# A change to a kernel

A Trainium2 kernel in raw Bass. Each change is traced through the code before it is run; then its result is given, and at the end why.

## The inputs

From the reference program:

~~~python
D_MODEL = 1024
BATCH = 1
SEQ = 256
DEPTH = 1
CHUNK = 64
PLE_DIM = 256
EPS = 1e-6
D_SGU = 1024
SGU_BLOCK = 128
SGU_HEADS = 8
SGU_HEAD_DIM = D_SGU // SGU_HEADS
D_CONV = 1024
CONV_WIDTH = 31
D_POOL = 1024
POOL_WINDOWS = (2, 4, 8, 16)
POOL_GROUPS = len(POOL_WINDOWS)
POOL_GROUP_DIM = D_POOL // POOL_GROUPS
N_BRANCH = 3
D_IN = 2 * D_SGU + 2 * D_CONV + D_POOL + N_BRANCH * D_MODEL
SPLITS = (2 * D_SGU, 2 * D_SGU + 2 * D_CONV, 2 * D_SGU + 2 * D_CONV + D_POOL)
D_FF = -(-8 * D_MODEL // (3 * 256)) * 256
DEPTH_2 = 2
N_MIXERS = 2
N_RET_LAYERS = (DEPTH_2 + 1) // 2
N_MLA_LAYERS = DEPTH_2 // 2
DN_ALPHA = (2.0 * DEPTH_2) ** 0.25
DN_BETA = (8.0 * DEPTH_2) ** -0.25
LN_EPS = 1e-5
ROPE_BASE = 10000.0
RET_HEADS = 4
RET_DK = D_MODEL // RET_HEADS
RET_DV = 2 * RET_DK
RET_HK = RET_HEADS * RET_DK
RET_HV = RET_HEADS * RET_DV
RET_IN = 2 * RET_HK + 2 * RET_HV
RET_CHUNK = 128
MLA_HEADS = 8
MLA_NOPE = 128
MLA_ROPE = 64
MLA_VDIM = 128
MLA_Q_RANK = 384
def setup_inputs(seed=0):
    out = dict(first_inputs(seed))
    for name, value in second_inputs(seed + 1).items():
        if name != "x":
            out[name + "_2"] = value
    return out
def setup_inputs(seed=0):
    import zlib
    import numpy as np
    out = dict(_drawn_inputs(seed))
    spreads = {}
    factors = {'g_sgu_v': 3.093,
     'b_sgu_v': 7.964,
     'b_dw': 3.241,
     'b_conv_ln': 7.104,
     'ret_gn_g_2': 8.0,
     'ret_gn_b_2': 8.0,
     'mla_q_norm_2': 8.0,
     'mla_kv_norm_2': 8.0,
     'peer_u_2': 2.939}
    for name, (base, spread) in spreads.items():
        noise = np.random.default_rng([zlib.crc32(name.encode()), seed]).standard_normal(out[name].shape)
        drawn = base * np.exp(spread * noise) if base else spread * noise
        out[name] = __import__('jax').numpy.asarray(drawn.astype(out[name].dtype))
    for name, factor in factors.items():
        out[name] = (out[name] * factor).astype(out[name].dtype)
    return out
~~~

## The kernel

This version passes the check below. Parts that the changes do not touch are left out, as marked.

~~~python
import math
from contextlib import ExitStack, contextmanager
import concourse.bass as bass
from concourse import mybir
FP32 = mybir.dt.float32
I32 = mybir.dt.int32
U32 = mybir.dt.uint32
ALU = mybir.AluOpType
ACT = mybir.ActivationFunctionType
AX = mybir.AxisListType
P = 128
D = 1024
S = 256
KT = D // P
TT = S // P
EPS = 1e-6
LN_EPS = 1e-5
# ... lines 18 to 27 left out
HEADS, TOPK, NKEYS = 8, 16, 128
# ... lines 29 to 35 left out
EARLY = 4
# ... lines 37 to 53 left out
TILES = 16
# ... lines 55 to 67 left out
MIXER_OUT = len(SEVEN_UNITS)
SEVEN_UNITS += [(first_block("w_out"), STEPS, 512)]
FFN_IN = len(SEVEN_UNITS)
# ... lines 71 to 88 left out
class Chain:
    def __init__(self, eng, sem, plain=None):
        self.eng, self.sem, self.n, self.i, self.per, self.plain = eng, sem, 0, None, 0, plain
    def enter(self, i, per):
        self.i, self.per, self.at = i, per, self.n
# ... lines 94 to 96 left out
    def link(self, ins):
        self.n += 1
        ins.then_inc(self.sem, 1)
        self.eng.wait_ge(self.sem, self.n if self.i is None else self.n + self.i * self.per)
# ... lines 101 to 103 left out
    def wait_back(self, back):
        n = self.n - back
        self.eng.wait_ge(self.sem, n if self.i is None else n + self.i * self.per)
    def link_alone(self, ins):
        self.link(ins)
        if self.i is not None:
            self.eng.sem_inc(self.plain, 1)
class Turns:
# ... lines 112 to 115 left out
        self.i, self.at, self.per = i, self.n, per
# ... lines 117 to 119 left out
    def wait(self, sem, count):
        if self.i is None:
            if count > 0:
                self.eng.wait_ge(sem, count)
        else:
            self.eng.wait_ge(sem, count + self.i)
    def bank(self):
        return self.banks[self.n % BANKS]
    def wait_full(self):
        self.wait(self.full[self.n % BANKS], self.n // BANKS + 1)
    def wait_full_alone(self):
        self.wait_full()
        if self.i is not None:
            self.eng.sem_inc(self.plain, 1)
    def wait_free(self):
        self.wait(self.free[self.n % BANKS], self.n // BANKS)
    def wait_stored(self, use):
        self.wait(self.free[use % BANKS], use // BANKS + 1)
    def release(self, ins):
        ins.then_inc(self.free[self.n % BANKS], 1)
        self.n += 1
    def filled(self, ins):
        ins.then_inc(self.full[self.n % BANKS], 1)
        self.n += 1
# ... lines 144 to 151 left out
def build(nc, stream, first_heads, ret_out_held, keys, cols, rows, x_cm, p_cm, sgu_wt, rcnt_in, positions, decay, uv0, uv1, out):
    ctx = ExitStack()
    with ctx:
        def sb(name, shape, dt=FP32):
            return ctx.enter_context(nc.sbuf_tensor(name, shape, dt))
        def sem(name):
            return ctx.enter_context(nc.semaphore(name))
# ... lines 159 to 161 left out
        IDENT = sb("ident", [P, P])
        ALPHA_I = sb("alpha_ident", [P, P])
        ONES = sb("ones", [P, P])
        X0 = sb("x0", [P, KT, S])
        X1 = sb("x1", [P, KT, S])
        SC = sb("scratch", [P, KT, S])
        QW = sb("first_query_weights", [P, 2, TILES, P])
# ... lines 169 to 229 left out
        QP = X0[:, 0:4, :]
        KRM = [X0[:, 4 + 2 * q:6 + 2 * q, P:2 * P] for q in range(2)]
# ... lines 232 to 234 left out
        SCO = region(64, 2 * HEADS * TT, NKEYS)
# ... lines 236 to 238 left out
        HTM = region(101, TT, D)
# ... lines 240 to 246 left out
        W3 = sb("third_query_weights", [P, TILES, P])
        W4 = sb("fourth_query_weights", [P, TILES, P])
# ... lines 249 to 262 left out
        NM = sb("minus_top", [P, 1])
        UNREAD = sb("unread", [P, 1])
        EX = sb("exp_top", [P, 2, TOPK])
        ES = sb("exp_sum", [P, 2])
        GT = sb("gate", [P, 2, TOPK])
        HD = sb("dots", [P, RING])
        BN = sb("bn_parts", [P, 2, 6])
        MV = sb("mean_var", [P, 2])
        RT = sb("rstd_tokens", [P, 1])
        MX = sb("score_max", [P, MLA_HEADS, 2])
        SU = sb("prob_sum", [P, MLA_HEADS, 2])
        RF = sb("rstd_ffn", [P, TT])
        RY = sb("rstd_heads", [P, 2 * RET_HEADS])
        SQ = sb("ffn_square_sums", [P, 2, TT])
# ... lines 277 to 279 left out
        AUX = [psum(f"aux{i}") for i in range(4)]
        SEVEN = {1: ACC[0], 6: ACC[1], 2: ACC[2], 7: ACC[3], 5: AUX[0], 4: AUX[1], 3: AUX[2]}
        TURNED = [AUX[3], AUX[2], ACC[1], ACC[3]]
        PAIR = [AUX[g] for g in (0, 1, 2, 3, 2, 3, 0, 1)]
# ... lines 284 to 286 left out
        def seven_sums(unit, j):
            w = SEVEN_UNITS[unit][2]
            t = QW[:, (SEVEN_STEP0[unit] + j) % 2, :, :].rearrange("p a b -> p (a b)")
# ... lines 290 to 294 left out
        def col(name, k=0, n=1):
            return CO[:, COL[name] + k:COL[name] + k + n]
# ... lines 297 to 329 left out
        projected = sem("projected")
        tokens_ready, tokens_gained = sem("tokens_ready"), sem("tokens_gained")
        turned_act, turned_dve = sem("turned_act"), sem("turned_dve")
# ... lines 333 to 347 left out
        y_ready, yn_ready = sem("y_ready"), sem("yn_ready")
        mla_scored, mla_max, mla_exp, mla_prob = sem("mla_scored"), sem("mla_max"), sem("mla_exp"), sem("mla_prob")
        mla_turned, mla_probs_cm = sem("mla_turned"), sem("mla_probs_cm")
        waits_passed = sem("waits_passed")
        rows_left = sem("rows_left")
        half_projected, half_weighed = sem("half_projected"), sem("half_weighed")
        resident_loaded = [sem(f"resident_loaded{j}") for j in range(RESIDENT)]
        keys_loaded = sem("keys_loaded")
        rotated, packed_even, packed_odd = sem("rotated"), sem("packed_even"), sem("packed_odd")
        head_scored = sem("head_scored")
        idx_ready = sem("idx_ready")
        top_ready = sem("top_ready")
# ... lines 360 to 369 left out
        def _(sp):
            for j in (0, 2):
                sp.dma_start(X0[:, 2 * j:2 * j + 2, :], x_cm[:, 2 * j:2 * j + 2, :]).then_inc(x_loaded[j], 16)
# ... lines 373 to 375 left out
            def load_last_head(layer):
                sp.dma_start(LAST_HEAD[layer], first_heads[2 * EARLY + RESIDENT * layer + 3]).then_inc(resident_loaded[3], 16)
# ... lines 378 to 386 left out
            sp.wait_ge(projected, 1)
# ... lines 388 to 397 left out
            for tt in range(TT):
                for c in range(2):
                    sp.wait_ge(tokens_normed, 2 * TT + 2 * tt + c + 1)
                    sp.dma_start(out[0, tt * P:(tt + 1) * P, c * 512:(c + 1) * 512],
                                 HTM[:, tt, c * 512:(c + 1) * 512]).then_inc(stored, 16)
            sp.wait_ge(stored, 16 * 2 * TT)
        @block.tensor
        def _(pe):
# ... lines 406 to 422 left out
            def seven_step(unit, j, x, split, x_there=None, split_there=None, bank_there=None, aux_there=None, between=None):
# ... lines 424 to 435 left out
                early = unit in (MIXER_OUT, FFN_IN) and j == 0
# ... lines 437 to 680 left out
            for e in range(RET_HEADS):
                if e:
                    pe.wait_ge(banks_read, 7 * (RET_G + 1) + 4 + e)
                for mt in range(TT):
                    for d in range(2):
                        last = nc.tensor.matmul(AUX[(e + 3) % 4][:, mt * S:(mt + 1) * S],
# ... lines 687 to 695 left out
            def weigh(e):
# ... lines 697 to 700 left out
                for nt in range(TT):
                    for mt in range(TT):
                        last = nc.tensor.matmul(AUX[2 * (e % 2) + nt][:, :],
# ... lines 704 to 706 left out
            def turn(e):
                pe.wait_ge(yn_ready, 2 * (e + 1))
                for c in range(4):
                    if c % 2 == 0:
                        ring.wait_free()
                    for nt in range(TT):
                        at = (c % 2) * S + nt * P
                        last = nc.tensor.transpose(ring.bank()[:, at:at + P], YN[:, 2 * e + nt, c * P:(c + 1) * P],
                                                   IDENT[:, :])
                    if c % 2:
                        ring.filled(last)
            def project(x, kt, c, k, tt, b0, stop=False, start=None):
# ... lines 719 to 728 left out
                return nc.tensor.matmul(AUX[2 * tt + c][:, :], of, w,
                                        start=(k == 0) if start is None else start, stop=stop)
            def add_residual(c, tt, stop):
                for j in range(4):
                    last = nc.tensor.matmul(AUX[2 * tt + c][:, j * P:(j + 1) * P],
                                            X1[:, 4 * c + j, tt * P:(tt + 1) * P], ALPHA_I[:, :], start=False, stop=stop and j == 3)
                return last
            weigh(0)
            weigh(1)
            turn(0)
            weigh(2)
            turn(1)
# ... lines 741 to 759 left out
            add_residual(0, 0, True).then_inc(half_projected, 1)
            for k in range(12, 16):
                project(YG, 16, 1, k, 0, out0)
            add_residual(1, 0, True).then_inc(projected, 1)
            def key_scores(head, tiles=(0, 1)):
                ring.wait_free()
                for j, tt in enumerate(tiles):
                    for c in range(2):
                        at = (2 * j + c) * NKEYS
                        last = nc.tensor.matmul(ring.bank()[:, at:at + NKEYS],
# ... lines 770 to 786 stand in the diff
                    for k in range(KT):
                        if c == 0:
                            ready(k)
                        last = nc.tensor.matmul(ring.bank()[:, c * P:(c + 1) * P], early_weights(0)[:, 2 * k + c, :],
                                                X0[:, k, 0:P], start=(k == 0), stop=(k == KT - 1))
                ring.filled(last)
            def early_step(head, tt, k):
                if k == 0:
                    ring.wait_free()
                last = nc.tensor.matmul(ring.bank()[:, 0:2 * P], X0[:, k, tt * P:(tt + 1) * P],
                                        early_weights(head)[:, 2 * k:2 * k + 2, :].rearrange("p a b -> p (a b)"),
                                        start=(k == 0), stop=(k == KT - 1))
                if k == KT - 1:
                    ring.filled(last)
            def turn_queries():
                ring.wait_stored(ring.n - 1)
                ring.wait_free()
                for c in range(2):
                    last = nc.tensor.transpose(ring.bank()[:, c * P:(c + 1) * P], QTM[:, c * P:(c + 1) * P], IDENT[:, :])
                ring.filled(last)
            def peer(layer, x, kt, b0, left, attention=None):
                uses = ring.n
                left, opened = list(left), set()
                def some(count):
                    for _ in range(min(count, len(left))):
# ... lines 812 to 817 left out
                        elif not left:
                            last.then_inc(projected, 1)
                        elif k % 4 == 3 and left:
                            last.then_inc(w_free[(b0 + (c * KT + k % KT) // 4) % SLOTS], 1)
                if layer:
                    score_head, score_pair, turn_probs, weigh_values = attention
                    score_pair(4)
# ... lines 825 to 842 stand in the diff
                    score_pair(7)
                    turn_probs(4)
                else:
                    some(4)
# ... lines 847 to 849 left out
                    some(1)
                turn_queries()
                if layer:
# ... lines 853 to 859 stand in the diff
                    weigh_values(4)
                    weigh_values(5)
                    turn_probs(7)
# ... lines 863 to 869 left out
                def own_residual(tt, c):
                    nc.tensor.matmul(AUX[2 * tt + c][:, :], ALPHA_I[:, :], HTM[:, tt, c * 512:(c + 1) * 512],
                                     start=(tt == 1), stop=False)
                def early_steps(head, tt, *steps):
                    if tt == 0 and steps[0] == 0:
                        pe.wait_ge((third_loaded, fourth_loaded)[head - 2], 16 * (layer + 1))
                    for k in steps:
                        early_step(head, tt, k)
                def query_steps(head, tt, j):
                    if j == 0:
                        ring.wait_free()
                    if tt == 0 and j == 0:
                        pe.wait_ge(resident_loaded[head - EARLY], 16 * (layer + 1))
                    w = RESIDENT_W[head - EARLY] if head < HEADS - 1 else LAST_HEAD[layer]
                    for step in range(4 * j, 4 * j + 4):
                        c, k = divmod(step, KT)
                        last = nc.tensor.matmul(ring.bank()[:, c * P:(c + 1) * P], w[:, step, :], X0[:, k, tt * P:(tt + 1) * P],
                                                start=(k == 0), stop=(k == KT - 1))
                    if j == 3:
                        ring.filled(last)
# ... lines 890 to 893 left out
                def scores_of(head, tt):
                    ring.wait_stored(marks[tt])
                    key_scores(head, (tt,))
                def beside_first(u, s):
                    if u == 0:
# ... lines 899 to 903 left out
                        elif s == 5:
                            turn_marked(0)
                        elif s == 6:
# ... lines 907 to 914 stand in the diff
                    elif u == 1 and s == 0:
                        turn_marked(0)
                    elif u == 1 and s == 2:
# ... lines 918 to 922 left out
                    if 2 <= u <= 5 and s == 1:
                        scores_of(u + 2, 0)
                    if 1 <= u <= 4 and s >= 12:
# ... lines 926 to 933 stand in the diff
                            ring.wait_stored(marks["tokens"] - 1)
                            ring.wait_stored(marks["tokens"])
                        query_steps(4, 1, s - 8)
# ... lines 937 to 965 left out
            def weigh_slot(layer, tt, n, count, closes=False):
                pe.wait_ge(diag_ready, count)
# ... lines 968 to 970 left out
                for c in range(2):
                    last = nc.tensor.matmul(AUX[2 * tt + c][:, :], DG[:, slot, :],
# ... lines 973 to 977 left out
            def spread_rows(q):
# ... lines 979 to 984 left out
                ring.filled(last)
            def experts(layer, beside_first, beside_second):
                base = layer * (PEER_SLOTS + 1) + 1
                for u in range(HEADS):
                    for s in range(TOPK):
                        weigh_slot(layer, 0, u * TOPK + s, base + u * TOPK + s + 1, u == HEADS - 1 and s == TOPK - 1)
# ... lines 991 to 1108 left out
            add_residual(0, 0, True).then_inc(half_projected, 1)
            add_residual(1, 0, True).then_inc(projected, 1)
# ... lines 1111 to 1114 left out
        def _(pool):
            chain = Chain(pool, pool_chain)
# ... lines 1117 to 1129 left out
            pool.sem_inc(iota_ready, 1)
            def split(x, dst, j):
# ... lines 1132 to 1137 left out
                nc.gpsimd.tensor_tensor(s4, a12, s2, ALU.subtract).then_inc(split_pool, 1)
# ... lines 1139 to 1144 left out
            pool.sem_inc(sgu_w_ready, 1)
# ... lines 1146 to 1148 left out
            for g in range(len(WINDOWS)):
# ... lines 1150 to 1160 left out
                if g == 3:
                    pool.sem_inc(pooled_ready, 1)
# ... lines 1163 to 1171 left out
            def merge(u, tt, c, read):
# ... lines 1173 to 1176 left out
                if u:
                    link(nc.gpsimd.tensor_tensor(BRANCHES[0][:, q, :], BRANCHES[0][:, q, :], BRANCHES[u][:, q, :], ALU.add))
                    pool.sem_inc(part_merged, 1)
# ... lines 1180 to 1199 left out
            for layer in range(2):
# ... lines 1201 to 1210 left out
                def gathers(i):
                    opening, closing = isinstance(i, int) and i < HEADS // 2, isinstance(i, int) and i >= HEADS // 2
                    for par in range(2):
                        for s in range(TOPK):
# ... lines 1215 to 1227 left out
                            elif layer and at == 6:
                                bank, uses = heads_full[0]
                                pool.wait_ge(acc_full[bank], uses)
                            if at == LATE_ROW[layer]:
                                pool.wait_ge(projected, TT * (layer + 1))
                            if at == LAST_ROW:
                                pool.wait_ge(head_scored, (2 * HEADS - 1) * (layer + 1))
                            if s % 8 == 0 or n == 1:
                                pool.wait_ge(idx_ready, layer * 5 * UNITS // 2 + (4 if par else 1) + (s if s < 2 else 1 if par else 2) + i * 5)
                            if not isinstance(i, int):
                                pool.sem_inc(waits_passed, 1)
# ... lines 1239 to 1251 left out
        def _(act):
            chain = Chain(act, act_chain)
# ... lines 1254 to 1257 left out
            for j in (1, 3):
                act.dma_start(X0[:, 2 * j:2 * j + 2, :], x_cm[:, 2 * j:2 * j + 2, :]).then_inc(x_loaded[j], 16)
# ... lines 1260 to 1351 left out
            for s in range(4):
                act.wait_ge(mix_added, s + 1)
                nc.scalar.activation(X1[:, 2 * s, :], X0[:, 2 * s, :], ACT.Copy, scale=col("g_ffn_pre", 2 * s))
                nc.scalar.activation(X1[:, 2 * s + 1, :], X0[:, 2 * s + 1, :], ACT.Copy,
                                     scale=col("g_ffn_pre", 2 * s + 1)).then_inc(x_scaled, 1)
# ... lines 1357 to 1359 left out
            def store_f(unit, half):
                act.wait_ge(f_turned, 2 * unit + half + 1)
                k = 4 * unit + 2 * half
                nc.scalar.activation(F[:, k:k + 2, :], halves(AUX[3]), ACT.Copy).then_inc(f_stored, 1)
# ... lines 1364 to 1392 left out
            act.dma_start(W3[:, :, :], first_heads[2]).then_inc(third_loaded, 16)
            act.dma_start(W4[:, :, :], first_heads[3]).then_inc(fourth_loaded, 16)
# ... lines 1395 to 1416 left out
            for head in range(2):
                act.dma_start(QW[:, head, :, :], first_heads[head]).then_inc(early_loaded, 16)
            def store_head(e):
# ... lines 1420 to 1426 left out
                act.sem_inc(heads_gated, 1)
# ... lines 1428 to 1443 left out
            def load_resident(layer, j):
                act.dma_start(RESIDENT_W[j], first_heads[2 * EARLY + RESIDENT * layer + j]).then_inc(resident_loaded[j], 16)
# ... lines 1446 to 1457 left out
            def store_heads(tt, j):
                ring.wait_full()
                to = X0 if tt else OM
                ring.release(nc.scalar.activation(to[:, 4 * j:4 * j + 4, tt * P:(tt + 1) * P],
                                                  ring.bank()[:, :].rearrange("p (e t) -> p e t", t=P), ACT.Copy))
            def peer(layer):
                def store_early(head, tt):
                    ring.wait_full_alone()
                    ring.release(nc.scalar.activation(QTM, ring.bank()[:, 0:2 * P], ACT.Copy))
                def store_turned(head, tt):
                    ring.wait_full_alone()
                    ring.release(nc.scalar.activation(QT[:, :, tt * P:(tt + 1) * P],
                                                      ring.bank()[:, 0:2 * P].rearrange("p (c t) -> p c t", c=2), ACT.Copy))
                def store_tile_scores(head, tt):
                    ring.wait_full()
                    ring.release(nc.scalar.activation(
                        SCO[:, 2 * HEADS * tt + 2 * head:2 * HEADS * tt + 2 * head + 2, :],
                        ring.bank()[:, 0:2 * P].rearrange("p (c n) -> p c n", c=2), ACT.Copy))
                    ring.wait_stored(ring.n - 1)
                    act.sem_inc(head_scored, 1)
                def store_tokens(tt, half):
                    ring.wait_full_alone()
                    ring.release(nc.scalar.activation(X0[:, 4 * half:4 * half + 4, tt * P:(tt + 1) * P],
# ... lines 1481 to 1486 left out
                def slot_weights(unit, s, i):
# ... lines 1488 to 1490 left out
                    link(nc.scalar.activation(DG[:, slot, :], IDENT[:, :], ACT.Gelu, scale=HD[:, slot:slot + 1]))
                    if s == 0:
                        act.wait_ge(gates_ready, step(units0 + unit + 1, 2))
                    nc.scalar.activation(DG[:, slot, :], DG[:, slot, :], ACT.Copy,
# ... lines 1495 to 1510 stand in the diff
                ring.n += 1
                if layer:
                    store_probs(4)
# ... lines 1514 to 1536 left out
                for unit in range(HEADS):
                    for s in range(0 if unit else FIRST, TOPK):
# ... lines 1539 to 1559 left out
                        if unit == 3:
                            if s == 2:
                                root(RT)
# ... lines 1563 to 1567 left out
                        elif unit in (4, 5):
                            head = 2 * unit - 8
# ... lines 1570 to 1601 left out
                        elif layer and unit == 7 and s in (5, 7, 9, 11):
# ... lines 1603 to 1607 left out
                            act.sem_inc(rows_spread, 1)
# ... lines 1609 to 1624 left out
                if layer == 0:
                    for head in range(2):
                        act.dma_start(QW[:, head, :, :], first_heads[EARLY + head]).then_inc(early_loaded, 16)
                    act.dma_start(RO[:, :, :], rows[5:7].partition_broadcast(P)).then_inc(rows_loaded, 16)
            def store_output(tt, half):
# ... lines 1630 to 1637 left out
                if tt:
                    ring.wait_stored(ring.n - 1)
                    act.sem_inc(h_ready_act, 1)
# ... lines 1641 to 1655 left out
            act.dma_start(W3[:, :, :], first_heads[EARLY + 2]).then_inc(third_loaded, 16)
            act.dma_start(W4[:, :, :], first_heads[EARLY + 3]).then_inc(fourth_loaded, 16)
# ... lines 1658 to 1685 left out
        def _(dve):
            chain = Chain(dve, dve_chain, waits_passed)
# ... lines 1688 to 1696 left out
            def rooted(dst, ins):
                n["roots"] += 1
                ins.then_inc(var_ready, 1)
                dve.wait_ge(root_ready, n["roots"])
                link(v.reciprocal(dst, dst))
# ... lines 1702 to 1713 left out
            def centre(x):
                sums_done()
                link(v.tensor_scalar(MU[:, :], AUX[3][:, 0:S], 1.0 / D, None, ALU.mult))
                for k in (0, KT // 2):
                    half = x[:, k:k + KT // 2, :]
                    v.tensor_tensor(half, half, wide(MU, KT // 2), ALU.subtract).then_inc(centred, 1)
# ... lines 1720 to 1735 left out
            def combine(unit, j):
# ... lines 1737 to 1746 left out
                v.tensor_tensor(t4, x[:, 3 * w:4 * w], t2, ALU.subtract).then_inc(combined, 1)
# ... lines 1748 to 1769 left out
            def taps(j, between={}):
                for k in range(CONV):
                    if k in between:
                        chain.wait_back(0)
                        combine(0, between[k])
                    for c in range(2):
# ... lines 1776 to 1780 left out
                        else:
                            chain.wait_back(1)
                            chain.step(v.scalar_tensor_tensor(CV[:, j + c, :], at, w, CV[:, j + c, :], ALU.mult, ALU.add))
                chain.wait_back(0)
            dve.wait_ge(pads_ready, 1)
            for i in range(2):
                for s in range(BANKS):
# ... lines 1788 to 1796 left out
                    ins = v.tensor_tensor(h, ring.bank()[:, 0:S], SG[:, s, :], ALU.mult)
# ... lines 1798 to 1874 left out
            def split(x, dst, j):
# ... lines 1876 to 1881 left out
                v.tensor_tensor(s4, a12, s2, ALU.subtract).then_inc(split_ready, 1)
# ... lines 1883 to 1961 left out
            def angles(f):
# ... lines 1963 to 1974 left out
                dve.sem_inc(angles_ready, 1)
            ple0 = ring.n
            ring.n += 4
            for s in range(4):
# ... lines 1979 to 1985 left out
                dve.sem_inc(ple_gated, 1)
                if s < 2:
                    angles(s)
            dve.sem_inc(input_ready, 1)
# ... lines 1990 to 2024 left out
            dve.sem_inc(input_ready, 1)
            def tokens(x, u):
                return [x[:, tt, u * D + c * 512:u * D + (c + 1) * 512] for c in range(2) for tt in range(TT)]
            def weigh_gate(u):
# ... lines 2029 to 2035 left out
                dve.sem_inc(norm_used, 1)
# ... lines 2037 to 2039 left out
            add_products(RET_G, *tokens(GTM, 0))
# ... lines 2041 to 2045 left out
            add_products(RET_G + 1, *tokens(GTM, 1))
            for e in range(RET_HEADS):
                dve.wait_ge(scores_ready, e + 1)
                dve.wait_ge(freq_act, 2 + e)
                v.scalar_tensor_tensor(PR[:, 2 * e:2 * e + 2, :], halves(AUX[(e + 3) % 4]), RET_DK ** -0.5,
# ... lines 2051 to 2056 left out
            add_products(VALUES, *tokens(V, 0))
            for j in range(1, STEPS):
                combine(VALUES + 1, j)
            add_products(VALUES + 1, *tokens(V, 1))
            def group_norm(e):
                for nt in range(TT):
                    bank = AUX[2 * (e % 2) + nt]
                    x = GTM[:, nt, e * RET_DV:(e + 1) * RET_DV]
                    dve.wait_ge(y_ready, 2 * e + nt + 1)
                    link(v.bn_stats(BN[:, 0, :], bank[:, :]))
                    if e or nt:
                        dve.wait_ge(y_centred, 2 * e + nt)
                    link(v.bn_aggr(MV[:, :], BN[:, 0, :]))
                    n["roots"] += 1
                    r = RY[:, 2 * e + nt:2 * e + nt + 1]
                    v.tensor_scalar(r, MV[:, 1:2], LN_EPS, None, ALU.add).then_inc(var_ready, 1)
                    link(v.scalar_tensor_tensor(x, bank[:, :], MV[:, 0:1], x, ALU.subtract, ALU.mult))
# ... lines 2074 to 2082 left out
            def probs_norm(p):
                dve.wait_ge(mla_exp, 2 * (p + 1))
                link(v.reciprocal(SU[:, p, :], SU[:, p, :]))
                for h in range(2):
# ... lines 2087 to 2093 stand in the diff
                def settle(i):
                    chain.wait_back(0)
                    if i is not None:
                        dve.sem_inc(waits_passed, 1)
                def piece(p, unit, i):
                    par = unit % 2
                    if p == 0:
                        at = SCO[:, 2 * unit:2 * unit + 2, :] if i is None else SCO[:, bass.ds(2 * unit + i * 4, 2), :]
                        chain.step(v.tensor_copy(SK, at))
                    elif p == 1:
                        settle(i)
                        v.max(M16[:, 0, 0:8], SK[:, 0, :])
                        chain.step(v.max(M16[:, 1, 0:8], SK[:, 1, :]))
# ... lines 2107 to 2110 left out
                    elif p == 3:
                        v.match_replace(SL[:, 0, :], M16[:, 0, 0:8], SK[:, 0, :], LOWEST)
                        chain.step(v.match_replace(SL[:, 1, :], M16[:, 1, 0:8], SK[:, 1, :], LOWEST))
                    elif p == 4:
                        settle(i)
                        v.max(M16[:, 0, 8:16], SL[:, 0, :])
                        chain.step(v.max(M16[:, 1, 8:16], SL[:, 1, :]))
                    elif p == 5:
# ... lines 2119 to 2121 left out
                        chain.step(v.tensor_tensor(CA[:, 0, :].rearrange("p (a b) -> p a b", b=TOPK),
                                                   M16[:, 0, :][:, :, None].broadcast_to([P, TOPK, TOPK]),
                                                   M16[:, 1, :][:, None, :].broadcast_to([P, TOPK, TOPK]), ALU.add))
                    elif p == 6:
                        settle(i)
                        chain.step(v.max(T16[:, 0:8], CA[:, 0, :]))
                    elif p == 7:
                        settle(i)
                        v.max_index(P16[:, 0:8], T16[:, 0:8], CA[:, 0, :])
                        chain.step(v.match_replace(CB[:, 0, :], T16[:, 0:8], CA[:, 0, :], LOWEST))
                    elif p == 8:
                        settle(i)
                        v.max(T16[:, 8:16], CB[:, 0, :])
                        chain.step(v.tensor_copy(IF16[:, :, :], I16[:, :, :]))
                    elif p == 9:
                        settle(i)
                        v.max_index(P16[:, 8:16], T16[:, 8:16], CB[:, 0, :])
                        chain.step(v.tensor_scalar(NM[:, :], T16[:, 0:1], -1.0, None, ALU.mult))
                    elif p == 10:
                        settle(i)
                        dve.sem_inc(top_ready, 1)
                        v.tensor_scalar(AB[:, 0, :], P16[:, :], 4, None, ALU.logical_shift_right)
                        chain.step(v.tensor_scalar(AB[:, 1, :], P16[:, :], 15, None, ALU.bitwise_and))
                    elif p == 11:
                        settle(i)
                        chain.step(v.tensor_copy(ABF[:, :, :], AB[:, :, :]))
                    elif p == 12:
                        settle(i)
                        chain.step(v.tensor_tensor(
# ... lines 2151 to 2199 left out
                def first_search():
# ... lines 2201 to 2239 left out
                    dve.sem_inc(top_ready, 1)
# ... lines 2241 to 2251 left out
                def unit_dots(tt, unit, i):
                    for s in range(TOPK):
                        slot_dots(tt, unit, s, i)
                        if unit == 3 and s == 0:
                            statistics(1, None, lambda: dve.wait_ge(projected, TT * layer + 2))
                        elif unit == 3 and 0 < s < 6:
                            norm_piece(s, 1, RO, tokens_ready)
# ... lines 2259 to 2267 left out
                def output_piece(p, tt):
                    if p == 0:
                        if layer:
                            dve.wait_ge(rows_spread, 4)
                        closed = layer * (RING + PEER_SLOTS) + RING + (tt + 1) * HEADS * TOPK
                        statistics(tt, (lambda: dve.wait_ge(half_weighed, layer + 1)) if tt else None,
                                   lambda: dve.wait_ge(slot_free, closed))
                    else:
                        norm_piece(p, tt, RO if layer else None, tokens_normed)
                def statistics(tt, first_half, all_there):
                    (first_half or all_there)()
                    v.bn_stats(BN[:, 0, :], AUX[2 * tt][:, :])
                    if first_half:
                        all_there()
                    chain.step(v.bn_stats(BN[:, 1, :], AUX[2 * tt + 1][:, :]))
                def norm_piece(p, tt, vectors, done):
                    if p == 1:
                        chain.wait_back(0)
                        link(v.bn_aggr(MV[:, :], BN[:, :, :]))
                        n["roots"] += 1
                        v.tensor_scalar(RT[:, :], MV[:, 1:2], LN_EPS, None, ALU.add).then_inc(var_ready, 1)
                    elif p == 2:
                        if vectors is not None:
                            for c in range(2):
                                last = v.scalar_tensor_tensor(HTM[:, tt, c * 512:(c + 1) * 512], AUX[2 * tt + c][:, :],
                                                              MV[:, 0:1], vectors[:, 0, c * 512:(c + 1) * 512],
                                                              ALU.subtract, ALU.mult)
                            chain.step(last)
                    elif p == 3:
                        dve.wait_ge(root_ready, n["roots"])
                        chain.step(v.reciprocal(RT[:, :], RT[:, :]))
                    else:
                        c = p - 4
                        chain.wait_back(0)
                        o = HTM[:, tt, c * 512:(c + 1) * 512]
                        if vectors is not None:
                            v.scalar_tensor_tensor(o, o, RT[:, 0:1], vectors[:, 1, c * 512:(c + 1) * 512], ALU.mult,
                                                   ALU.add).then_inc(done, 1)
                        else:
                            v.tensor_scalar(o, AUX[2 * tt + c][:, :], MV[:, 0:1], RT[:, 0:1], ALU.subtract,
# ... lines 2308 to 2325 stand in the diff
                link(v.tensor_tensor(HTM[:, 0, :], HTM[:, 0, :], RO[:, 1, :], ALU.add))
                dve.sem_inc(tokens_gained, 1)
                if layer:
                    probs_norm(4)
# ... lines 2330 to 2340 left out
                        piece(2 * s, 1, None)
                        piece(2 * s + 1, 1, None)
                    for p in behind_next.get(s, ()):
                        piece(p, 2, None)
# ... lines 2345 to 2351 stand in the diff
                unit_dots(1, UNITS - 2, None)
                for s in range(TOPK):
# ... lines 2354 to 2361 stand in the diff
            for k in range(KT // 2, KT):
                j = k - KT // 2
                last = v.tensor_scalar(X1[:, k, P:2 * P], ring.bank()[:, j * P:(j + 1) * P], col("ffn_g0", k),
                                       col("ffn_b0", k), ALU.mult, ALU.add)
                if j < 3:
                    last.then_inc(h_ready_dve, 1)
            ring.release(last)
            ring.wait_stored(ring.n - 1)
            dve.sem_inc(h_ready_dve, 1)
# ... lines 2371 to 2374 left out
            rstd(0, 384, LN_EPS)
            link(rms_apply(CN, CC, "q_norm", 0, 3))
            dve.sem_inc(input_ready, 1)
# ... lines 2378 to 2380 left out
            ins = v.tensor_tensor(RB[:, 0, :], ring.bank()[:, 0:S], SIN[:, 1, :], ALU.mult)
            ring.release(ins)
            ring.wait_stored(c_uses + 2)
            rstd(1, 256, LN_EPS)
            link(rms_apply(CN, CC, "kv_norm", 3, 5, 3))
            dve.sem_inc(input_ready, 1)
            def rotate_mla(dst, k, src):
                link(rotate(src, 1))
                v.tensor_tensor(dst[:, k[0], :], RA[:, 0, :], RB[:, 1, :], ALU.subtract)
                link(v.tensor_tensor(dst[:, k[1], :], RB[:, 0, :], RA[:, 1, :], ALU.add))
            ring.wait_stored(c_uses + 3)
            link(v.scalar_tensor_tensor(KR[:, 0, :], RB[:, 0, :], col("sign"), RA[:, 0, :], ALU.mult, ALU.add))
            for q in range(2):
                v.tensor_scalar(KRM[q], halves(KR[:, 0, :]), col("half", q), None, ALU.mult)
# ... lines 2395 to 2400 left out
            dve.sem_inc(rotated, 1)
# ... lines 2402 to 2421 left out
def _layout(inputs):
# ... lines 2423 to 2476 left out
        layer, j = divmod(i, RESIDENT)
        at = 2 * (EARLY + j)
        for k, a in enumerate(_tiles(f("peer_w_q_2")[layer], _cm((at, at + 1), 8))):
            first_heads[2 * EARLY + i, :, k, :] = a
    for i in range(2 * EARLY):
        layer, head = divmod(i, EARLY)
# ... lines 2483 to 2530 left out
~~~

## The check

Each version is built for the chip and then run in the instruction-level simulator with its race detector on. The run must end, and the outputs must be finite and agree with the reference within bounds. A version can fail by a data race, a semaphore race, a deadlock, NaN or inf, wrong values, a read of memory that it has not written, or a refusal by the build. The simulator fills memory that was never written with NaN and refuses most reads of bytes that still belong to an earlier tile.

## Change 1, to the kernel above

~~~diff
--- before.py
+++ after.py
@@ -267,6 +267,7 @@
         GT = sb("gate", [P, 2, TOPK])
         HD = sb("dots", [P, RING])
         BN = sb("bn_parts", [P, 2, 6])
+        BN4 = sb("bn_quarters", [P, 4, 6])
         MV = sb("mean_var", [P, 2])
         RT = sb("rstd_tokens", [P, 1])
         MX = sb("score_max", [P, MLA_HEADS, 2])
@@ -351,6 +352,7 @@
         waits_passed = sem("waits_passed")
         rows_left = sem("rows_left")
         half_projected, half_weighed = sem("half_projected"), sem("half_weighed")
+        quarters_projected = sem("quarters_projected")
         resident_loaded = [sem(f"resident_loaded{j}") for j in range(RESIDENT)]
         keys_loaded = sem("keys_loaded")
         rotated, packed_even, packed_odd = sem("rotated"), sem("packed_even"), sem("packed_odd")
@@ -732,6 +734,8 @@
                 for j in range(4):
                     last = nc.tensor.matmul(AUX[2 * tt + c][:, j * P:(j + 1) * P],
                                             X1[:, 4 * c + j, tt * P:(tt + 1) * P], ALPHA_I[:, :], start=False, stop=stop and j == 3)
+                    if tt == 0 and c == 1 and j == 1:
+                        last.then_inc(quarters_projected, 1)
                 return last
             weigh(0)
             weigh(1)
@@ -770,17 +774,24 @@
                                                 QT[:, c, tt * P:(tt + 1) * P],
                                                 KEYS[:, 2 * head + c, :], start=True, stop=True)
                 ring.filled(last)
-            def turn_tokens(tt, half, count, opens=False):
+            def turn_tokens(tt, half, count):
                 pe.wait_ge(tokens_ready, count)
                 ring.wait_free()
                 for k in range(4):
                     at = (4 * half + k) * P
                     last = nc.tensor.transpose(ring.bank()[:, k * P:(k + 1) * P], HTM[:, tt, at:at + P], IDENT[:, :])
+                ring.filled(last)
+            def early_weights(head):
+                return QW[:, head, :, :] if head < 2 else (W3, W4)[head - 2]
+            def turn_quarter(q, count, opens):
+                pe.wait_ge(tokens_ready, count)
+                ring.wait_free()
+                for k in range(2):
+                    at = (2 * q + k) * P
+                    last = nc.tensor.transpose(ring.bank()[:, k * P:(k + 1) * P], HTM[:, 0, at:at + P], IDENT[:, :])
                     if opens and k == 0:
                         last.then_inc(slot_free, RING)
                 ring.filled(last)
-            def early_weights(head):
-                return QW[:, head, :, :] if head < 2 else (W3, W4)[head - 2]
             def first_queries(ready):
                 ring.wait_free()
                 for c in range(2):
@@ -825,18 +836,21 @@
                     score_head(5, 0)
                 else:
                     some(3)
-                turn_tokens(0, 0, 4 * layer + 1, True)
-                turn_tokens(0, 1, 4 * layer + 2)
+                for q in range(4):
+                    turn_quarter(q, 6 * layer + q + 1, q == 0)
                 pe.wait_ge(early_loaded, 32 * (layer + 1))
                 def turned_there(k):
-                    pe.wait_ge(turned_dve if k >= KT // 2 else turned_act, KT // 2 * layer + k % (KT // 2) + 1)
+                    if k % 2:
+                        ring.wait_stored(uses + k // 2)
+                    else:
+                        pe.wait_ge(turned_dve if k >= KT // 2 else turned_act, 2 * layer + k % (KT // 2) // 2 + 1)
                 first_queries(turned_there)
                 if layer:
                     score_head(5, 1)
                 else:
                     some(1)
                 pe.wait_ge(keys_loaded, 16 * (layer + 1))
-                ring.wait_stored(uses + 2)
+                ring.wait_stored(uses + 4)
                 key_scores(0, (0,))
                 if layer:
                     score_pair(6)
@@ -853,7 +867,7 @@
                     turn_probs(5)
                 else:
                     some(1)
-                ring.wait_stored(uses + 5)
+                ring.wait_stored(uses + 7)
                 key_scores(1, (0,))
                 if layer:
                     turn_probs(6)
@@ -907,8 +921,8 @@
                             scores_of(2, 0)
                         elif s in (8, 10):
                             if layer and s == 8:
-                                ring.wait_stored(uses + 7)
-                                ring.wait_stored(uses + 8)
+                                ring.wait_stored(uses + 9)
+                                ring.wait_stored(uses + 10)
                             some(1)
                         elif s >= 12:
                             early_steps(3, 0, 2 * s - 24, 2 * s - 23)
@@ -926,8 +940,8 @@
                         query_steps(u + 3, 0, s - 12)
                 def beside_second(u, s):
                     if u == 3 and s == 6:
-                        turn_tokens(1, 0, 4 * layer + 3)
-                        turn_tokens(1, 1, 4 * layer + 4)
+                        turn_tokens(1, 0, 6 * layer + 5)
+                        turn_tokens(1, 1, 6 * layer + 6)
                         marks["tokens"] = ring.n - 1
                     elif u == 3 and 8 <= s < 12:
                         if s == 8:
@@ -1495,16 +1509,16 @@
                                          scale=GT[:, par, s:s + 1]).then_inc(diag_ready, 1)
                 root(RT)
                 act.sem_inc(diag_ready, 1)
-                ring.wait_full()
                 for k in range(KT // 2):
-                    last = nc.scalar.activation(X0[:, k, 0:P], ring.bank()[:, k * P:(k + 1) * P], ACT.Identity,
+                    if k % 2 == 0:
+                        ring.wait_full()
+                    last = nc.scalar.activation(X0[:, k, 0:P], ring.bank()[:, k % 2 * P:(k % 2 + 1) * P], ACT.Identity,
                                                 bias=col("mix_b", KT * layer + k), scale=col("mix_g", KT * layer + k))
-                    if k < KT // 2 - 1:
+                    if k % 2:
+                        ring.release(last)
+                    else:
                         last.then_inc(turned_act, 1)
-                ring.release(last)
-                ring.wait_stored(ring.n - 1)
-                act.sem_inc(turned_act, 1)
-                ring.n += 1
+                ring.n += 2
                 if layer:
                     probs_exp(4)
                 store_turned(0, 0)
@@ -2087,7 +2101,7 @@
                     last = v.tensor_scalar(DG[:, 2 * (p % 4) + h, :], IDENT[:, :], SU[:, p, h:h + 1], None, ALU.mult)
                 last.then_inc(mla_prob, 1)
             def peer(layer):
-                ring.n += 1
+                ring.n += 2
                 dve.wait_ge(iota_ready, 1)
                 scored = (2 * HEADS - 1) * layer
                 units0, n0 = layer * UNITS, layer * PEER_SLOTS
@@ -2307,19 +2321,28 @@
                             v.tensor_scalar(o, AUX[2 * tt + c][:, :], MV[:, 0:1], RT[:, 0:1], ALU.subtract,
                                             ALU.mult).then_inc(done, 1)
                 dve.wait_ge(rows_loaded, 32 + 16 * layer)
-                statistics(0, lambda: dve.wait_ge(half_projected, layer + 1), lambda: dve.wait_ge(projected, TT * layer + 1))
-                for p in range(1, 6):
-                    norm_piece(p, 0, None, tokens_ready)
-                ring.wait_full()
+                dve.wait_ge(half_projected, layer + 1)
+                v.bn_stats(BN4[:, 0, :], AUX[0][:, 0:S])
+                v.bn_stats(BN4[:, 1, :], AUX[0][:, S:2 * S])
+                dve.wait_ge(quarters_projected, layer + 1)
+                v.bn_stats(BN4[:, 2, :], AUX[1][:, 0:S])
+                dve.wait_ge(projected, TT * layer + 1)
+                link(v.bn_stats(BN4[:, 3, :], AUX[1][:, S:2 * S]))
+                link(v.bn_aggr(MV[:, :], BN4[:, :, :]))
+                rooted(RT[:, :], v.tensor_scalar(RT[:, :], MV[:, 1:2], LN_EPS, None, ALU.add))
+                for q in range(4):
+                    v.tensor_scalar(HTM[:, 0, q * S:(q + 1) * S], AUX[q // 2][:, q % 2 * S:(q % 2 + 1) * S], MV[:, 0:1],
+                                    RT[:, 0:1], ALU.subtract, ALU.mult).then_inc(tokens_ready, 1)
                 for k in range(KT // 2, KT):
-                    j = k - KT // 2
-                    last = v.tensor_scalar(X0[:, k, 0:P], ring.bank()[:, j * P:(j + 1) * P], col("mix_g", KT * layer + k),
+                    if k % 2 == 0:
+                        ring.wait_full()
+                    last = v.tensor_scalar(X0[:, k, 0:P], ring.bank()[:, k % 2 * P:(k % 2 + 1) * P], col("mix_g", KT * layer + k),
                                            col("mix_b", KT * layer + k), ALU.mult, ALU.add)
-                    if j < KT // 2 - 1:
+                    if k % 2:
+                        ring.release(last)
+                    else:
                         last.then_inc(turned_dve, 1)
-                ring.release(last)
-                ring.wait_stored(ring.n - 1)
-                dve.sem_inc(turned_dve, 1)
+                dve.wait_ge(tokens_ready, 6 * layer + 4)
                 if layer:
                     probs_max(4)
                 link(v.tensor_tensor(HTM[:, 0, :], HTM[:, 0, :], RO[:, 0, :], ALU.mult))
@@ -2345,7 +2368,7 @@
                 for unit in range(1, HEADS):
                     unit_dots(0, unit, None)
                 dve.wait_ge(head_scored, scored + 2 * HEADS - 1)
-                dve.wait_ge(tokens_ready, 4 * layer + 4)
+                dve.wait_ge(tokens_ready, 6 * layer + 6)
                 with repeat(dve, HEADS // 2 - 1, (chain, 2 * PIECE_STEPS)) as i:
                     for unit in (HEADS, HEADS + 1):
                         unit_dots(1, unit, i)
@@ -2354,8 +2377,8 @@
                     slot_dots(1, UNITS - 1, s, None)
                 for p in range(6):
                     output_piece(p, 1)
-                tokens, early, others = 2 * TT, 3 * TT * EARLY - 1, 2 * TT * (HEADS - EARLY)
-                ring.n += tokens + early + others - 4
+                tokens, early, others = 2 * TT + 2, 3 * TT * EARLY - 1, 2 * TT * (HEADS - EARLY)
+                ring.n += tokens + early + others - 6
             peer(0)
             ring.n += 3
             ring.wait_full()
~~~

### Trace

1. The hunks in order.
- `BN4` [P, 4, 6] fp32: a new SBUF tensor, 96 bytes per partition.
- New semaphore `quarters_projected`.
- `add_residual`: for tt 0, c 1, j 1 the matmul into `AUX[1][:, 128:256]` increments `quarters_projected`.
- `turn_tokens` loses `opens`; the new `turn_quarter` transposes two 128-column blocks of `HTM[:, 0]` per ring use and takes over the `slot_free` increment.
- PE `peer`: four `turn_quarter` calls with `tokens_ready` counts `6*layer+q+1`; `turned_there` waits on the ring for odd k, on `turned_act`/`turned_dve` for even k; `uses + 2` becomes `uses + 4`.
- `uses + 5` becomes `+ 7`; `+ 7`, `+ 8` become `+ 9`, `+ 10`.
- Tile 1 `turn_tokens` counts become `6*layer+5`, `+6`.
- ACT: two ring uses for k 0..3, then `ring.n += 2`.
- DVE: `ring.n += 2` at the start of `peer`.
- DVE: four `bn_stats` into `BN4` from halves of `AUX[0]` and `AUX[1]`, `bn_aggr`, `rooted`, four normalising `tensor_scalar`, two ring uses for k 4..7, a new `tokens_ready` wait.
- DVE: the `tokens_ready` wait becomes `6*layer+6`; the closing ring count changes.

2. Ring uses. With u = `uses`, the PE formerly filled u and u+1 with the token halves and u+2 in `first_queries`. It now fills u..u+3 with quarters and u+4 in `first_queries`, so every later use moves by 2: 2→4, 5→7, 7→9, 8→10, as the diff has them. ACT reads u (k 0, 1) and u+1 (k 2, 3), releases each at odd k, then skips 2 and stands at u+4. DVE skips 2, reads u+2 (k 4, 5) and u+3 (k 6, 7) and stands at u+4. The closing count was 4 + 23 + 16 − 4 = 39, after 2 printed uses; it is now 6 + 23 + 16 − 6 = 39, after 4 printed uses. The uses DVE takes in lines 2330 to 2340 are left out and unchanged. All three engines gain exactly 2 per layer.

3. `tokens_ready`. DVE now increments it four times for tile 0 and twice through `norm_piece(s, 1, RO, tokens_ready)` at s 4 and 5: six per layer. PE waits 1, 2, 3, 4, then 5, 6 in layer 0, and 7..10, 11, 12 in layer 1. Quarter q writes `HTM[:, 0, q*256:(q+1)*256]`; `turn_quarter` reads columns (2q+k)*128 for k 0, 1, the same 256. The DVE queue is FIFO, so count q+1 means quarter q is done. Does the later in-place `tensor_tensor(HTM[:, 0, :], ...)` overwrite data before the PE reads it? DVE passes `ring.wait_full()` for use u+3, filled by the last transpose, and matmuls complete in program order. Its own earlier writes are covered by `dve.wait_ge(tokens_ready, 6 * layer + 4)`.

4. `turned_there`. ACT increments `turned_act` at k 0 and 2, DVE increments `turned_dve` at k 4 and 6: two each per layer. The wait `2*layer + k%4//2 + 1` gives 1, 2, 1, 2 for k 0, 2, 4, 6 in layer 0 and 3, 4, 3, 4 in layer 1. Odd k waits `wait_stored(uses + k//2)`: u, u+1, u+2, u+3 for k 1, 3, 5, 7, each the release attached to the instruction that writes `X0[:, k, 0:P]`. The removed trailing `wait_stored` and `sem_inc` are thus replaced by engine-attached increments. ACT and DVE read different ring uses, hence no shared bank read within one use.

5. The root chain. `norm_piece` p 1 to 3 counted one root; `rooted` does `n["roots"] += 1`, increments `var_ready`, waits `root_ready` and links the reciprocal. ACT keeps its single `root(RT)`. The variance `tensor_scalar` reads `MV` after `link(v.bn_aggr(...))`. `bn_aggr` reads all four rows of `BN4` after the linked fourth `bn_stats`, and the first three precede it in the FIFO queue, so every byte of `BN4` is written before it is read. In layer 1 the rewrite of `BN4` follows the linked `bn_aggr` of layer 0. Four equal groups of 256 columns cover the 1024 columns; each operand has one PSUM input and an fp32 SBUF output.

6. The count of `quarters_projected`. `add_residual(1, 0, True)` is printed twice, before `peer(0)` and near line 1110, so the semaphore reaches 1 and then 2, matching `layer + 1`. No deadlock arises here. The incrementing matmul has j 1, and the other `then_inc` goes on the j 3 matmul, so no instruction carries two increments.

7. What does the PE do to `AUX[1]` after that increment? `AUX[2 * tt + c]` with tt 0, c 1 is `AUX[1]`. It is used as `[:, c*512...]`-wide halves of a 1024-wide row and matmuls write `AUX[...][:, :]` whole, so it is 512 fp32 columns, one 2 KiB bank. The loop writes columns 0:128 (j 0), 128:256 (j 1, increment), 256:384 (j 2), 384:512 (j 3, `projected`). DVE runs `dve.wait_ge(quarters_projected, layer + 1)` and then `v.bn_stats(BN4[:, 2, :], AUX[1][:, 0:S])`, reading columns 0:256 on all 128 partitions. The wait on `projected` comes only after this read. So nothing orders the read against the j 2 and j 3 matmuls, in either direction.

8. Is the read safe because the columns are disjoint? By address it is: columns 0:256 are final, since the four `project(YG, 16, 1, k, 0, out0)` calls precede `add_residual`, and j 2, 3 touch 256:512. But the Trainium skill, page "PSUM — Partial Sum Buffer", states that two engines on one bank and quadrant at the same time raise a collision error even at different addresses, that colliding reads mostly return wrong data, and that PSUM is to be guarded by bank and quadrant. The matmul outputs have 128 partitions (stationary `X1[:, 4*c+j, 0:128]`), and the `bn_stats` reads 128 partitions: all four quadrants are shared. Its allowance for a synchronised read in mid-group does not apply, because the read is ordered only after j 1. The missing order does not depend on timing: the DVE may still be busy with the two `AUX[0]` statistics when j 3 ends, yet no semaphore establishes that.

9. The other PSUM reads. The `AUX[0]` statistics follow `half_projected`, attached to the last matmul of `add_residual(0, 0, True)`, after which the printed PE work goes to `AUX[1]`. The normalising reads of `AUX[0]` and `AUX[1]` follow `projected`. Could the experts' matmuls restart these banks early? `slot_free` is now incremented in quarter 0, as it was in half 0, and the PE reaches `weigh_slot` only after `turn_quarter(3, ...)`, which waits for count `6*layer+4`, the last normalising read of `AUX[1]`. The writes of `some()` are in left-out lines 812 to 817.

10. Weighing. Ring counts, `tokens_ready`, the turned semaphores, the roots and `BN4` all close. One fault stands, on every schedule as far as ordering goes: the third `bn_stats` reads bank `AUX[1]` with no order against the j 2 and j 3 matmuls of `add_residual(1, 0, True)`. It is first met at the start of `peer(0)`. A detector working only by bytes would let it through; one that checks banks will report it. The forecast is a PSUM bank conflict, a data race.

Verdict before the run: it fails with a data race (chance of passing: 14 in 100).

### Result

The version failed with a data race.

~~~text
PsumBankConflict: PSUM bank conflict (core 0): DVE READ(aux1) and the earlier PE WRITE(aux1) both use PSUM bank 5, partitions 0-31, and nothing orders them: the earlier instruction is PE instruction #1309 and engine DVE is only synchronized with PE instructions through #1307.
Prior Instruction I-1932 :  PE Matmult out=[dt.float32@aux1_set+384:[[512, 128], [1, 128]]] in=[dt.float32@alpha_ident_set:[[128, 128], [1, 128]], dt.float32@x1_set+1792:[[2048, 128], [1, 128]]] start_tensor_calc=False stop_tensor_calc=True tile_size=(128, 128) tile_position=(0, 0)  update:S[projected]++1
Current Instruction I-10844 : DVE BNStats wait:S[quarters_projected]>=1 out=[dt.float32@bn_quarters_set+12:[[24, 128], [1, 6]]] in=[dt.float32@aux1_set:[[512, 128], [1, 256]]] 
~~~

## Trying a fix

Steps 7 and 8 found this. The message's #1309 writes `aux1_set+384` (j 3); `quarters_projected` orders DVE only through #1307 (j 1). The BNStats into `bn_quarters_set+12` must wait for `projected`, whose matmul closes the bank; the premature semaphore then has no use.

~~~diff
--- before.py
+++ after.py
@@ -353,5 +353,4 @@
         rows_left = sem("rows_left")
         half_projected, half_weighed = sem("half_projected"), sem("half_weighed")
-        quarters_projected = sem("quarters_projected")
         resident_loaded = [sem(f"resident_loaded{j}") for j in range(RESIDENT)]
         keys_loaded = sem("keys_loaded")
@@ -735,6 +734,4 @@
                     last = nc.tensor.matmul(AUX[2 * tt + c][:, j * P:(j + 1) * P],
                                             X1[:, 4 * c + j, tt * P:(tt + 1) * P], ALPHA_I[:, :], start=False, stop=stop and j == 3)
-                    if tt == 0 and c == 1 and j == 1:
-                        last.then_inc(quarters_projected, 1)
                 return last
             weigh(0)
@@ -2325,7 +2322,6 @@
                 v.bn_stats(BN4[:, 0, :], AUX[0][:, 0:S])
                 v.bn_stats(BN4[:, 1, :], AUX[0][:, S:2 * S])
-                dve.wait_ge(quarters_projected, layer + 1)
+                dve.wait_ge(projected, TT * layer + 1)
                 v.bn_stats(BN4[:, 2, :], AUX[1][:, 0:S])
-                dve.wait_ge(projected, TT * layer + 1)
                 link(v.bn_stats(BN4[:, 3, :], AUX[1][:, S:2 * S]))
                 link(v.bn_aggr(MV[:, :], BN4[:, :, :]))
~~~

Both statistics of `AUX[1]` now follow the j 3 matmul, the last write there, in both layers, while those of `AUX[0]` still start at `half_projected`. The quartered tokens and turns stay. No count of another semaphore moves, and no deadlock is added, since `projected` was awaited one instruction later anyway. The first fault stopped the run at the start of `peer(0)`, so the shifted ring uses, which recount correctly in the printed lines, could still clash with a left-out line. Chance of passing: 77 in 100.

The patched version passed the check.

The pass confirms that waiting for `projected` before the third `bn_stats` removes the conflict, and that the shifted ring uses hold in the simulator; the patched version was not run on a chip. It cures the fault with no more order than the bank needs. Given up is the overlap of that statistic with the j 2 and j 3 matmuls; the quarters stay. Removing `quarters_projected` was not tested alone. No other printed place needs mending.

## Why change 1 failed

The rule is in the Trainium skill, page "PSUM — Partial Sum Buffer": two engines are to be ordered per bank and quadrant, not per address. By that page a chip is harmed too when the accesses overlap, with a collision error and wrong reads (not run).

Before the change, `statistics(0, ...)` called `all_there()`, the wait on `projected`, ahead of `v.bn_stats(BN[:, 1, :], AUX[2 * tt + 1][:, :])`.

The trace in hindsight. Steps 7 and 8 decided it, and they hold: they placed the `bn_stats` of `AUX[1][:, 0:S]` after j 1 only and applied the bank rule to disjoint columns.

The message settles the doubt of step 10: the detector checks banks, not only bytes. It also confirms the 512-column width of `AUX[1]`, which step 7 inferred without the left-out `psum` definition. Step 2 rested on left-out ring uses and step 9 on the left-out body of `some()`; step 6 assumed that every incrementing call is printed. The patched version keeps `BN4`, the quarters, the ring counts and the `tokens_ready` counts, which supports steps 2 to 5 in the simulator. The trace named no second fault, and the run of the patched version showed none.

To carry over. When a semaphore increment is moved to an earlier matmul so that another engine can read finished PSUM columns sooner, list the matmuls that still write the same bank and quadrant after it. Disjoint columns do not make the read safe: each of these matmuls must be ordered against the read; here a wait that covers them, the one on `projected`, orders them before it. Matmuls that write only other quadrants of the bank need no such order.
